# A change to a kernel

A Trainium2 kernel in raw Bass. Each change is traced through the code before it is run; then its result is given, and at the end why.

## The inputs

From the reference program:

~~~python
D_MODEL = 1024
BATCH = 1
SEQ = 512
DEPTH = 2
N_MIXERS = 2
EXPAND = 2
D_INNER = EXPAND * D_MODEL
HEAD_SIZE = 64
N_HEADS = D_INNER // HEAD_SIZE
LORA_DECAY = 64
LORA_A = 64
LORA_V = 32
N_LERP = 6
CONV_WIDTH = 3
N_RWKV = (DEPTH + 1) // 2
N_CONV = DEPTH // 2
RMS_EPS = 1e-6
GN_EPS = 64e-5
L2_EPS = 1e-12
DEPTH_2 = 1
CHUNK = 64
Q_BLOCK = 128
MIX = D_MODEL
W_LRU = MIX // 2
LRU_BLOCKS = 8
LRU_BW = W_LRU // LRU_BLOCKS
LRU_C = 8.0
CONV_A = 4
SB_HEADS = 4
SB_DH = MIX // 4 // SB_HEADS
SB_W = SB_HEADS * SB_DH
DF_HEADS = 4
DF_DV = MIX // 4 // DF_HEADS
DF_DQK = DF_DV // 2
DF_W = DF_HEADS * DF_DV
D_FF = ((8 * D_MODEL // 3 + 255) // 256) * 256
CONV_FF = 3
EPS = 1e-6
IN_SIZES = [W_LRU, W_LRU, SB_W, SB_W, SB_W, DF_W, DF_W, DF_W]
P_IN = sum(IN_SIZES)
_drawn_inputs = setup_inputs
def setup_inputs(seed=0):
    out = dict(first_inputs(seed))
    for name, value in second_inputs(seed + 1).items():
        if name != "x":
            out[name + "_2"] = value
    return out
def setup_inputs(seed=0):
    import zlib
    import numpy as np
    out = dict(_drawn_inputs(seed))
    spreads = {}
    factors = {'a_w1': 3.423,
     'a_w2': 3.43,
     'a_lnw': 3.863,
     'a_lnb': 3.524,
     'norm1_g_2': 3.2,
     'conv_a_b_2': 8.134,
     'b_rgate_2': 34.947,
     'b_igate_2': 32.836,
     'lam_k1_2': 8.0,
     'subln_g_2': 27.882,
     'norm2_g_2': 11.216,
     'conv_ff_b_2': 23.057,
     'final_g_2': 22.881}
    for name, (base, spread) in spreads.items():
        noise = np.random.default_rng([zlib.crc32(name.encode()), seed]).standard_normal(out[name].shape)
        drawn = base * np.exp(spread * noise) if base else spread * noise
        out[name] = __import__('jax').numpy.asarray(drawn.astype(out[name].dtype))
    for name, factor in factors.items():
        out[name] = (out[name] * factor).astype(out[name].dtype)
    return out
~~~

## The kernel

This version passes the check below. Parts that the changes do not touch are left out, as marked.

~~~python
from contextlib import ExitStack
import numpy as np
import concourse.bass as bass
from concourse import mybir
ALU = mybir.AluOpType
ACT = mybir.ActivationFunctionType
AX_X = mybir.AxisListType.X
F32 = mybir.dt.float32
F32R = mybir.dt.float32r
P = 128
T = 512
D = 1024
DC = D // P
DI = 2048
IC = DI // P
HD = 64
# ... lines 17 to 24 left out
FC = DFF // P
PIN = 2560
IN_ORDER = np.r_[0:1536, 1792:2304, 1536:1792, 2304:2560]
LVL = 6
# ... lines 29 to 34 stand in the diff
          ("conv_a_w_2", 4 * LRU), ("conv_a_b_2", LRU), ("b_rgate_2", LRU), ("b_igate_2", LRU), ("lru_lambda_2", LRU),
          ("subln_g_2", P),
          ("norm2_g_2", D), ("conv_ff_w_2", 6 * DFF), ("conv_ff_b_2", 2 * DFF), ("final_g_2", D)]
# ... lines 38 to 46 left out
CCOL = {}
# ... lines 48 to 80 left out
def need(eng, sem, n):
    if isinstance(n, int) and n <= 0:
        return
    eng.wait_ge(sem, n)
def apart(eng):
    eng.nop(nofuse=True)
class Sems:
    def __init__(self, nc, ctx, phase):
        self.nc, self.ctx, self.phase, self.have = nc, ctx, phase, {}
        ctx.callback(self.clear)
    def __call__(self, name):
        if name not in self.have:
            self.have[name] = self.ctx.enter_context(self.nc.semaphore(f"{self.phase}_{name}"))
        return self.have[name]
    def clear(self):
        numbers = sorted(s.num for s in self.have.values())
        first = 0
        for n in range(1, len(numbers) + 1):
            if n == len(numbers) or numbers[n] != numbers[n - 1] + 1:
                self.nc.gpsimd.sem_clear(range(numbers[first], numbers[n - 1] + 1))
                first = n
        self.nc.all_engine_barrier()
def products(pe, out, w_hi, w_lo, x_hi, x_lo, ks, first=True, last=True):
# ... lines 104 to 109 left out
def split_lo(dve, lo, full, hi):
    return dve.tensor_tensor(lo, full, hi.bitcast(F32), ALU.subtract)
def norm_factor(act, S, tag, bank, rstd, eps):
    act.activation(rstd, bank, ACT.Ln, bias=eps).then_inc(S(tag + "_ln"), 1)
    act.wait_ge(S(tag + "_ln"), 1)
    act.activation(rstd, rstd, ACT.Exp, scale=-0.5).then_inc(S(tag + "_rstd"), 1)
def program(nc, ins, out):
    with ExitStack() as top:
        def sbt(ctx, name, shape, dt=F32, side="left"):
            return ctx.enter_context(nc.sbuf_tensor(name, shape, dt, side=side))
        def pair(ctx, name, chunks, side="left"):
            return [sbt(ctx, name + part, [P, chunks, T], F32R, side) for part in ("_hi", "_lo")]
        psum = top.enter_context(nc.psum_tensor("bank", [P, 8, T], F32))
        bank = [psum[:, i, :] for i in range(8)]
# ... lines 124 to 126 left out
        C = {n: con[:, CCOL[n]:CCOL[n] + k] for n, k in CONSTS}
        V = {n: par[:, PCOL[n]:PCOL[n] + k // P] for n, k in PARAMS}
        K = dict(nc=nc, ins=ins, out=out, bank=bank, psum=psum, C=C, V=V, eps=eps, con=con, par=par, sbt=sbt, pair=pair)
# ... lines 130 to 140 stand in the diff
def lerp_phase(K):
    nc, ins, bank, C, V = (K[n] for n in ("nc", "ins", "bank", "C", "V"))
    eps, gate, lerp, hidden, mixpar = (K[n] for n in ("eps", "gate", "lerp", "hidden", "mixpar"))
    RING, JOBS = 2, 4
    N = 2 * IC
    with ExitStack() as ctx:
        S = Sems(nc, ctx, "lerp")
        x = K["sbt"](ctx, "x_in", [P, DC, T])
# ... lines 149 to 152 left out
        raw, w_hi, w_lo = (K["sbt"](ctx, "g_" + n, [P, RING, DC * P], t) for n, t in
# ... lines 154 to 165 left out
        def _(sp):
# ... lines 167 to 170 left out
            for n in range(4):
                two = slice(2 * n, 2 * n + 2)
                sp.dma_start(x[:, two, :], ins["x"][:, two, :]).then_inc(S(f"x{n}"), 16)
            at = CCOL["row_mean"]
            sp.dma_start(K["con"][:, at:at + P], ins["consts"][:, at:at + P]).then_inc(S("row_mean"), 16)
            sp.dma_start(K["par"][:, :], ins["params"]).then_inc(S("param"), 16)
# ... lines 177 to 198 left out
        def _(pool):
# ... lines 200 to 205 left out
                pool.tensor_scalar(mixpar[:, :, n], V[name], a, b, ALU.mult, ALU.add).then_inc(S("mixpar"), 1)
# ... lines 207 to 210 left out
        def _(act):
# ... lines 212 to 218 left out
            def split(n):
                act.wait_ge(S(f"w{n % RING}"), 16 * (n // RING) + 16)
                need(act, S("g_mm"), n - RING + 1)
                act.activation(w_hi[:, n % RING, :], raw[:, n % RING, :], ACT.Copy).then_inc(S("whi"), 1)
# ... lines 223 to 265 left out
        def _(pe):
# ... lines 267 to 269 left out
            def job(n, ks=range(DC)):
# ... lines 271 to 277 left out
                at = n % RING
# ... lines 279 to 307 left out
        def _(dve):
# ... lines 309 to 316 left out
            def split(n):
                dve.wait_ge(S("whi"), n + 1)
                split_lo(dve, w_lo[:, n % RING, :], raw[:, n % RING, :], w_hi[:, n % RING, :]).then_inc(S("wlo"), 1)
# ... lines 320 to 356 left out
            for n in range(N):
# ... lines 358 to 363 left out
                if n < IC:
# ... lines 365 to 367 left out
                    dve.scalar_tensor_tensor(out=gate[:, n, :], in0=thg[:, n % 2, :], scalar=1.0,
                                             in1=bank[2 + n % JOBS][:, :], op0=ALU.add, op1=ALU.mult)\
                        .then_inc(S("gate"), 1)
# ... lines 371 to 385 left out
                            whole(e + 2)
# ... lines 387 to 392 stand in the diff
        wts = {n: [sbt(ctx, f"w_{n}_{part}", [P, DC * P], F32R) for part in ("hi", "lo")] for n in "kv"}
        lora = sbt(ctx, "w_lora2", [P, P])
        kap, bet, kd, vT = (sbt(ctx, n, [P, T]) for n in ("kap", "bet", "kd", "vT"))
        rt, bonus = sbt(ctx, "rt", [P, 2, T]), sbt(ctx, "bonus", [P, 2, T])
# ... lines 397 to 415 left out
        GK, GV = bank[0:2]
# ... lines 417 to 419 left out
        ROT = bank[4:6]
        X = bank[6:8]
        chunks = lambda ap: ap.rearrange("p (n t) -> p n t", t=HD)
        over = lambda ap, n: ap.rearrange("p (o k) -> p o k", o=1).broadcast_to([ap.shape[0], n, ap.shape[1]])
# ... lines 424 to 440 left out
        def _(sp):
            def load(c, p=None):
                need(sp, S("wlo_k"), c)
                sp.dma_start(raw["k"][:, :], ins["w_k"][c]).then_inc(S("w_k"), 16)
                need(sp, S("lora_mm"), 2 * c)
                sp.dma_start(lora[:, :], ins["lora2"][c]).then_inc(S("w_lora"), 16)
                need(sp, S("wlo_v"), 2 * c)
                sp.dma_start(raw["v"][:, :], ins["w_v"][c]).then_inc(S("w_v"), 16)
                need(sp, S("rt"), c)
                need(sp, S("bon"), c)
                sp.dma_start(rraw[:, :], K["r_all"][c]).then_inc(S("r_in"), 16)
            load(0)
# ... lines 453 to 458 stand in the diff
                pool.wait_ge(S("tanh_w"), n + 1)
# ... lines 460 to 482 left out
            pool.memset(decays[:, :, 0:1], 1.0).then_inc(S("ones"), 1)
# ... lines 484 to 489 stand in the diff
                act.wait_ge(S("lora_mm"), 2 * n + 1)
                act.wait_ge(S("chan"), n + 1)
                need(act, S("cum"), n)
                act.activation(ld[:, :], GV[:, :], ACT.Tanh, bias=chan[:, q, 0:1], scale=0.5).then_inc(S("tanh_w"), 1)
            def tanh_rate(n, q):
                act.wait_ge(S("lora_mm"), 2 * n + 2)
                need(act, S("bet"), n)
                act.activation(tha[:, :], GK[:, :], ACT.Tanh, bias=chan[:, q, 1:2], scale=0.5)\
# ... lines 498 to 506 left out
            def keys(n, q):
                act.wait_ge(S("k_mm"), n + 1)
                act.wait_ge(S("chan"), n + 1)
                need(act, S("kap"), n)
                act.activation(kk[:, :], GK[:, :], ACT.Copy, scale=chan[:, q, 4:5]).then_inc(S("kk0"), 1)
                need(act, S("kp"), n)
                need(act, S("bsum_mm"), n)
                act.activation(kraw[:, :], GK[:, :], ACT.Copy).then_inc(S("kraw"), 1)
# ... lines 515 to 517 left out
            def values(n):
                act.wait_ge(S("v_mm"), n + 1)
                need(act, S("bonus"), n)
                need(act, S("turn_mm"), 4 * (n - 1) + 2)
                act.activation(vT[:, :], GV[:, :], ACT.Copy).then_inc(S("vT"), 1)
            def split(n, name):
                act.wait_ge(S("w_" + name), 16 * n + 16)
                need(act, S(name + "_mm"), n)
                act.activation(wts[name][0][:, :], raw[name][:, :], ACT.Copy).then_inc(S("whi_" + name), 1)
# ... lines 527 to 540 left out
            def turned(c, k):
                act.wait_ge(S("turn_mm"), 4 * c + k + 1)
                if k == 0:
                    src = ROT[0][:, :].rearrange("p (b h k) -> p b h k", h=2, k=HD)
                    for j in range(2):
                        act.activation(XK[rows[1 - j], :, 1, 0:HD], src[rows[j], :, 1, :], ACT.Copy, scale=-1.0)
                    act.activation(XK[:, :, 0, 0:HD], src[:, :, 0, :], ACT.Copy, scale=-1.0).then_inc(S("turned"), 1)
# ... lines 548 to 551 left out
            def swapped(c, lv):
# ... lines 553 to 558 left out
                for j in range(2):
                    act.activation(swapT[rows[1 - j], :, :], invT[rows[j], 1, :, :], ACT.Copy).then_inc(S("swap"), 1)
            def outputs(c):
                act.wait_ge(S("y_mm"), c + 1)
                need(act, S("gated"), c)
# ... lines 564 to 593 stand in the diff
                act.wait_ge(S("tkg_mm"), c + 1)
                for h in range(2):
                    act.activation(NTG[:, :, h, :], X[h][:, :].rearrange("p (b t) -> p b t", t=P), ACT.Copy)\
                        .then_inc(S("tkg"), 1)
                if not last:
# ... lines 599 to 608 stand in the diff
            tanh_decay(0, 0)
# ... lines 610 to 613 left out
            split(1, "k")
# ... lines 615 to 623 stand in the diff
                hi, lo = wts[name]
                for j in range(DC):
                    w = slice(j * P, (j + 1) * P)
                    if j == 0:
                        if name == "k":
                            pe.wait_ge(S("wlo_k"), n + 1)
                            need(pe, S("bonus"), n)
# ... lines 631 to 653 left out
            def key_sums(n):
                pe.wait_ge(S("nsq"), n + 1)
                pe.wait_ge(S("tanh_a"), n + 1)
                pe.matmul(GK[:, :], C["head_sum"], nn[:, :], start=True, stop=True).then_inc(S("nn_mm"), 1)
# ... lines 658 to 670 left out
            def turn(c, k):
# ... lines 672 to 675 left out
                src = (kap, vT, bet, kd)[k]
# ... lines 677 to 692 left out
            def up_products(c, lv):
# ... lines 694 to 696 left out
                for b in range(TB):
                    for h in range(2):
                        for j in range(2):
                            right = invT[rows[j], 0, b, :] if h == 0 else swapT[rows[1 - j], b, :]
# ... lines 701 to 716 left out
            def chain(c, i):
# ... lines 718 to 728 left out
                for h in range(2):
                    m = pe.matmul(YS[j][rows[h], cols(b)], st[rows[h], i, :], rh[rows[h], cols(i)],
# ... lines 731 to 745 stand in the diff
                pe.wait_ge(S("bet"), c + 1)
# ... lines 747 to 752 left out
                need(pe, S("phi"), 2 * c)
# ... lines 754 to 791 stand in the diff
                apart(pe)
                for i in range(NCH):
                    b, j = divmod(i, 2)
# ... lines 795 to 801 stand in the diff
                apart(pe)
                for b in range(TB):
                    for h in range(2):
                        for j in range(2):
                            left = invT[rows[j], 0, b, :] if h == 0 else swapT[rows[1 - j], b, :]
# ... lines 807 to 813 stand in the diff
                apart(pe)
# ... lines 815 to 829 left out
                                      start=False, stop=False, skip_group_check=True)
# ... lines 831 to 837 stand in the diff
                    b, j = divmod(i, 2)
# ... lines 839 to 845 left out
            for _ in dense(0, "k", GK):
                pass
# ... lines 848 to 850 left out
            for _ in dense(0, "v", GV):
                pass
# ... lines 853 to 859 stand in the diff
                for name in ("kk0", "tanh_a", "kfac", "bon"):
                    need(dve, S(name), n - 1)
                dve.tensor_copy(chan[:, q, :], mixpar[:, n, 0:6]).then_inc(S("chan"), 1)
            def affines(c):
                need(dve, S("gated"), c)
                dve.tensor_copy(affine[:, :], mixpar[:, c, 6:8]).then_inc(S("aff"), 1)
# ... lines 866 to 870 left out
            def split(n, name, part, parts):
                dve.wait_ge(S("whi_" + name), n + 1)
                at = slice(part * DC * P // parts, (part + 1) * DC * P // parts)
                split_lo(dve, wts[name][1][:, at], raw[name][:, at], wts[name][0][:, at])\
                    .then_inc(S("wlo_" + name), 1)
# ... lines 876 to 884 left out
            def clamp(n):
                dve.wait_ge(S("nn_mm"), n + 1)
                dve.tensor_scalar(nn[:, :], GK[:, :], 1e-24, None, ALU.max).then_inc(S("nclamp"), 1)
# ... lines 888 to 915 left out
            def bonuses(n, p):
# ... lines 917 to 919 left out
                dve.tensor_tensor(bonus[:, p, :], GK[:, :], vT[:, :], ALU.mult).then_inc(S("bonus"), 1)
            def finished(c, p):
# ... lines 922 to 925 left out
                dve.wait_ge(S("bonus"), c + 1)
# ... lines 927 to 929 left out
                dve.scalar_tensor_tensor(out=gate[:, c, :], in0=yv[:, :], scalar=affine[:, 1:2], in1=gate[:, c, :],
                                         op0=ALU.add, op1=ALU.mult).then_inc(S("gated"), 1)
            def masked(dst, src, sem):
                dve.tensor_tensor(dst.rearrange("p b k t -> p b (k t)"), pairs(src), over(C["score_mask"], TB),
                                  ALU.mult).then_inc(S(sem), 1)
            def state(c, q, i):
                dve.wait_ge(S("st_mm"), 7 * c + i)
                b, j = divmod(i - 1, 2)
# ... lines 938 to 943 stand in the diff
                first = isinstance(c, int) and c == 0
# ... lines 945 to 966 left out
                dve.tensor_tensor(both(invT[:, :, :, :]), LA[:, :, :, 0, :].rearrange("p h b k -> p (h b) k"),
                                  over(C["level_first"], 2 * TB), ALU.mult).then_inc(S("inv0"), 1)
# ... lines 969 to 980 left out
                masked_low(1)
# ... lines 982 to 993 stand in the diff
                added(3)
                masked_low(4)
                if not last:
                    clamp(c + 1)
                added(4)
                if not last:
                    decay(c + 1)
                    key_factor(c + 1)
# ... lines 1002 to 1007 stand in the diff
                dve.wait_ge(S("phi_mm"), c + 1)
                for j in range(2):
                    at = slice(2, 7, 2) if j == 0 else slice(1, 6, 2)
                    dve.tensor_tensor(phi[:, at, :], thin(ROT[j][:, half:T])[:, 1 - j:4 - j, :], over(C["eye"], 3),
# ... lines 1012 to 1016 left out
                if not last:
# ... lines 1018 to 1020 left out
# ... lines 1021 to 1026 stand in the diff
            split(0, "v", 0, 2)
# ... lines 1028 to 1041 left out
            run(step)(dve)
# ... lines 1043 to 1055 stand in the diff
    SLOPE = [2.0 ** (-8.0 * (n + 1) / 4) for n in range(4)]
    UNITS, AT = [], {}
    def stage(tag, parts):
# ... lines 1059 to 1065 stand in the diff
    ITEMS = [("x", 0), ("y", 0), ("v", 0), ("w", 0), ("v", 1), ("w", 1),
# ... lines 1067 to 1088 left out
    for i, (kind, n) in enumerate(ITEMS):
        turns += {"g": [("gate", 2 * n + 1), ("gate", 2 * n + 2)], "o": [("half", n + 1)]}.get(
            kind, [("copied", evacuated(i))])
    turn_of = lambda i: sum(2 if kind == "g" else 1 for kind, _ in ITEMS[0:i])
    ORDER = [0, 1, 2, 3, 4, 6, 5, 7]
    stage("out3", [ins["w_out3"][n, :, 4 * P:DC * P] for n in range(DC)])
    stage("up", [ins["w_up"][n, g] for n in range(FC) for g in range(2)])
# ... lines 1096 to 1112 stand in the diff
        lp = sbt(ctx, "lp", [P, 16, 4])
# ... lines 1114 to 1118 left out
        gsub, one = sbt(ctx, "gsub", [P, 1]), sbt(ctx, "one", [P, 1])
# ... lines 1120 to 1126 stand in the diff
        ZAT = [0, 512, 1024, 896]
# ... lines 1128 to 1137 left out
        BANK = (5, 7)
# ... lines 1139 to 1145 left out
        rows = (slice(0, HD), slice(HD, P))
        N = lambda i: T - i * P
        of = lambda pair_: lambda k: (pair_[0][:, k, :], pair_[1][:, k, :])
        OUT = {"out1": (0, of(y), IC, "y1_lo", "b_norm"), "out2": (4, of(y), IC, "y2_lo", "gain2"),
               "out3": (0, lambda k: m(k + 4), 4, "m_lo", "norm2_g_2"),
               "down": (0, lambda k: (ff[0](k), ff[1](k)), FC, "ff_lo", None)}
        SUMS = {"out1": [("plain", 2)], "out2": [("plain", 6), ("next", 7)], "out3": [("plain", 6)],
# ... lines 1153 to 1161 stand in the diff
                if g == AT["conv"]:
                    sp.dma_start(lam[:, :, :],
                                 ins["lam"].rearrange("(o a) b -> o a b", o=1).broadcast_to([P, 4, 32]))\
                        .then_inc(S("lam"), 16)
                    sp.wait_ge(S("wbd0"), 1)
                    for r in range(2):
                        for q in range(2):
                            sp.dma_start(wbd[rows[r], q, :, rows[r]], ins["w_lru"][rows[r], q]).then_inc(S("wbd"), 16)
                    sp.dma_start(dist, ins["distance"][:, DIST[3]:DIST[4]]).then_inc(S("dist"), 16)
            for j in range(DC):
                sp.wait_ge(S("norm_out"), j + 1)
                sp.dma_start(out[:, j, :], x[:, j, :]).then_inc(S("stored"), 16)
            sp.wait_ge(S("stored"), 16 * DC)
        @block.gpsimd
        def _(pool):
# ... lines 1177 to 1186 left out
        def _(pe):
            def ready_order(g):
                return AT["out3"] <= g < AT["up"]
            def unit(g, to, src, ks, start, stop, ready=None):
                pe.wait_ge(S("wlo"), g + 1)
                for i, k in enumerate(ks):
                    if ready:
                        pe.wait_ge(S(ready), k + 1 + (4 if ready == "m_lo" else 0))
                    hi, lo = src(k)
                    tile = ORDER[k + 4] - 4 if ready_order(g) else i
                    whi, wlo = (w[:, g % RING, tile * P:(tile + 1) * P] for w in (w_hi, w_lo))
                    begin, end = start and i == 0, stop and i == len(ks) - 1
                    pe.matmul(to, whi, hi, start=begin, stop=False)
                    pe.matmul(to, whi, lo, start=False, stop=False)
                    last = pe.matmul(to, wlo, hi, start=False, stop=end)
# ... lines 1202 to 1211 stand in the diff
                for name, at in SUMS[tag]:
                    pe.wait_ge(S(f"{tag}_sum_{name}"), DC - 1)
                    pe.matmul(bank[at][:, :], C["row_mean"], sq[name][:, 0, :], start=True, stop=True)\
# ... lines 1215 to 1237 left out
            def between():
                for i, (kind, n) in enumerate(ITEMS):
                    for q in range(2 if kind == "g" else 1):
                        t = turn_of(i) + q
                        to = bank[BANK[t % 2]]
# ... lines 1243 to 1255 left out
                        if kind in "vw":
                            pe.wait_ge(S("wlo"), g + 2)
                            for b in range(2):
                                at = 2 * (kind == "w") + b
                                tk, part = slice(at * P, (at + 1) * P), to[:, 2 * b * P:2 * (b + 1) * P]
                                for k in range(DC):
                                    whi, wlo = (w[:, g % RING:g % RING + 2, k * P:(k + 1) * P] for w in (w_hi, w_lo))
                                    pe.matmul(part, h[0][:, k, tk], whi, start=(k == 0), stop=False)
                                    pe.matmul(part, h[0][:, k, tk], wlo, start=False, stop=False)
                                    last = pe.matmul(part, h[1][:, k, tk], whi, start=False, stop=(k == DC - 1))
# ... lines 1266 to 1273 left out
                        ks, src = (range(4), m) if kind == "o" else (range(DC), of(h))
                        for k in ks:
# ... lines 1276 to 1278 left out
                            whi, wlo = (w[:, g % RING, k * P:(k + 1) * P] for w in (w_hi, w_lo))
                            pe.matmul(to[:, :], whi, hi, start=(k == 0), stop=False)
                            pe.matmul(to[:, :], whi, lo, start=False, stop=False)
                            last = pe.matmul(to[:, :], wlo, hi, start=False, stop=(k == len(ks) - 1))
# ... lines 1283 to 1285 left out
            def attention():
                steps = between()
                def fill(n, s_):
                    for _ in range(STEPS[n][s_]):
                        next(steps)
# ... lines 1291 to 1299 left out
                for n in range(4):
# ... lines 1301 to 1316 left out
                    for i in range(TB - 1, -1, -1):
                        at = ZAT[i]
# ... lines 1319 to 1376 left out
            totals("down")
# ... lines 1378 to 1384 stand in the diff
                need(act, S("used"), g - RING + 1)
                act.activation(w_hi[:, g % RING, 0:width], raw[:, g % RAW, 0:width], ACT.Copy).then_inc(S("whi"), 1)
            def out_stage(tag, step, extra_work=None):
                for n in range(DC):
                    for u_ in range(per(tag)):
                        split(AT[tag] + per(tag) * n + u_ + RING)
                    act.wait_ge(S(tag + "_added"), n + 1)
                    gain = OUT[tag][4]
                    if gain:
                        act.activation(h[0][:, n, :], x[:, n, :], ACT.Copy, scale=gains(gain, n))\
                            .then_inc(S(f"h{step}_hi"), 1)
# ... lines 1396 to 1403 left out
            def factor(tag, name, to):
                (at,) = [b for s, b in SUMS[tag] if s == name]
                act.wait_ge(S(f"{tag}_total_{name}"), 1)
                act.activation(rs[:, to, :], bank[at][:, :], ACT.Ln, bias=eps[:, 0:1]).then_inc(S(tag + "_ln"), 1)
# ... lines 1408 to 1501 left out
            def attention():
# ... lines 1503 to 1508 left out
                for n in range(4):
# ... lines 1510 to 1534 left out
                    act.activation(mixed[hp, 4 + n // 2, :], bank[6][hp, :], ACT.Copy).then_inc(S("sb_out"), 1)
# ... lines 1536 to 1538 left out
                    act.activation(do[hp, :], bank[6][op, :], ACT.Copy).then_inc(S("do"), 1)
# ... lines 1540 to 1552 left out
            def up_stage():
                for n in range(FC):
                    g = AT["up"] + 2 * n + RING
                    for q in range(2):
# ... lines 1557 to 1560 left out
                        at = FC * q + n
                        act.wait_ge(S("z"), 2 * n + q + 1)
                        need(act, S("ff"), n)
                        act.activation(uu[:, q, :], z[:, q, :], ACT.Identity, bias=V["conv_ff_b_2"][:, at:at + 1],
                                       scale=V["conv_ff_w_2"][:, 4 * FC + at:4 * FC + at + 1]).then_inc(S("u0"), 1)
                        if q == 0:
                            act.wait_ge(S("tap1"), 2 * n + 1)
# ... lines 1568 to 1581 stand in the diff
            in_stage()
# ... lines 1583 to 1587 left out
            act.activation(rs[:, 0, :], rs[:, 0, :], ACT.Exp, scale=-0.5).then_inc(S("down_rstd"), 1)
# ... lines 1589 to 1595 stand in the diff
                split_lo(dve, w_lo[:, g % RING, 0:width], raw[:, g % RAW, 0:width], w_hi[:, g % RING, 0:width])\
                    .then_inc(S("wlo"), 1)
            def out_stage(tag, step, extra_work=None):
                at, _, _, _, gain = OUT[tag]
                U = per(tag)
                for n in range(DC):
                    g = AT[tag] + U * n
# ... lines 1603 to 1613 stand in the diff
                        dve.wait_ge(S(f"h{step}_hi"), n + 1)
                        dve.scalar_tensor_tensor(out=h[1][:, n, :], in0=x[:, n, :], scalar=gains(gain, n),
                                                 in1=h[0][:, n, :].bitcast(F32), op0=ALU.mult, op1=ALU.subtract)\
                            .then_inc(S(f"h{step}_lo"), 1)
                    if n:
                        for name, _ in SUMS[tag]:
# ... lines 1620 to 1624 left out
            def conv_stage():
                tap = lambda j, n: V["b_conv"][:, j * IC + n:j * IC + n + 1]
                for n in range(IC):
# ... lines 1628 to 1632 left out
                    dve.wait_ge(S("used"), g + 1)
# ... lines 1634 to 1637 left out
                    dve.wait_ge(S("used"), g + 2)
# ... lines 1639 to 1819 left out
            def attention():
                for n in range(4):
                    behind(n, 0)
                    for b in range(TB):
                        some = pr[:, :, DIST[b]:DIST[b + 1]]
# ... lines 1825 to 1875 left out
            def diagonal(t, done):
                mask = C["before"].rearrange("p (o t) -> p o t", o=1).broadcast_to([P, 2, P])
                for at, step in ((0, 512), (896, 128)):
                    two = t[:, at:at + 2 * step].rearrange("p (j t) -> p j t", j=2)[:, :, 0:P]
                    dve.tensor_tensor(two, two, mask, ALU.mult).then_inc(S(done), 1)
            def up_stage():
                for n in range(FC):
                    g = AT["up"] + 2 * n
                    for q in range(2):
                        at = FC * q + n
# ... lines 1886 to 1889 left out
                        dve.wait_ge(S("used"), g + q + 1)
# ... lines 1891 to 1910 left out
                                             op1=ALU.mult).then_inc(S("ff"), 1)
# ... lines 1912 to 1924 stand in the diff
            in_stage()
# ... lines 1926 to 1949 left out
    o["w_out1"] = tiles(a["a_w_out"][0])
# ... lines 1951 to 1962 left out
def kernel(**inputs):
# ... lines 1964 to 1967 left out
    ins = {n: nc.dram_tensor(f"in_{n}", a.shape, F32, kind="ExternalInput").ap() for n, a in arrays.items()}
# ... lines 1969 to 1973 left out
~~~

## The check

Each version is built for the chip and then run in the instruction-level simulator with its race detector on. The run must end, and the outputs must be finite and agree with the reference within bounds. A version can fail by a data race, a semaphore race, a deadlock, NaN or inf, wrong values, a read of memory that it has not written, or a refusal by the build. The simulator fills memory that was never written with NaN and refuses most reads of bytes that still belong to an earlier tile.

## Change 1, to the kernel above

~~~diff
--- before.py
+++ after.py
@@ -29,6 +29,8 @@
 FAR = 1e30
 DIST = [0, 1 * P, 3 * P, 6 * P, 10 * P]
 LN2 = 0.6931471805599453
+RAW, RING = 2, 4
+SPLIT_DONE, LOADED = 6, 8
 LAM_INIT = 0.8 - 0.6 * float(np.exp(0.0))
 PARAMS = [("a_norm", D), ("a_mu", 6 * D), ("a_w0", DI), ("a_a0", DI), ("a_kk", DI), ("a_ka", DI), ("a_rk", DI),
           ("a_lnw", DI), ("a_lnb", DI), ("b_norm", D), ("b_conv", 3 * DI), ("final_norm", D), ("norm1_g_2", D),
@@ -130,11 +132,19 @@
         with ExitStack() as right:
             gate = K["gate"] = sbt(right, "gate", [P, IC, T], side="right")
             K["gate_at"] = nc.sbuf_top
+            K["mixpar"] = sbt(right, "mixpar", [P, IC, 8])
+            K["dense"] = Sems(nc, right, "dense")
+            K["ring_at"] = at = -(-nc.sbuf_base // 32) * 32
+            K["ring"] = [nc.alloc_sbuf_tensor_at(n, [P, k, DC * P], d, offset=at + 4 * DC * P * f) for n, k, f, d in
+                         (("raw", RAW, 0, F32), ("w_hi", RING, RAW, F32R), ("w_lo", RING, RAW + RING, F32R))]
+            K["y"] = [nc.alloc_sbuf_tensor_at(n, [P, IC, T], F32R, offset=a) for n, a in
+                      (("y_hi", at + 4 * DC * P * (RAW + 2 * RING)), ("y_lo", K["gate_at"]))]
+            out1 = [ins["w_out1"][n, :, k * P:(k + DC) * P] for n in range(DC) for k in range(0, IC, DC)]
+            K["out1"] = [out1[0], out1[2], out1[1], out1[3]] + out1[4:]
             with ExitStack() as left:
                 K["lerp"] = {n: pair(left, f"lerp_{n}", DC) for n in "kv"}
                 K["r_all"] = nc.dram_tensor("r_all", (IC, P, T), F32).ap()
                 K["hidden"] = sbt(left, "hidden", [P, T])
-                K["mixpar"] = sbt(left, "mixpar", [P, IC, 8])
                 lerp_phase(K)
                 rwkv_phase(K)
             dense_phase(K)
@@ -387,6 +397,8 @@
 def rwkv_phase(K):
     nc, ins, bank, psum, C, V = (K[n] for n in ("nc", "ins", "bank", "psum", "C", "V"))
     eps, gate, lerp, hidden, mixpar, sbt = (K[n] for n in ("eps", "gate", "lerp", "hidden", "mixpar", "sbt"))
+    out_raw, out_hi, out_lo = K["ring"]
+    y, D = K["y"], K["dense"]
     with ExitStack() as ctx:
         S = Sems(nc, ctx, "mix")
         raw = {n: sbt(ctx, f"w_{n}", [P, DC * P]) for n in "kv"}
@@ -453,6 +465,10 @@
             load(1)
             with sp.Fori(2, IC) as c:
                 load(c)
+            sp.wait_ge(S("k_mm"), IC)
+            for g in range(LOADED):
+                need(sp, D("wlo"), g - RAW + 1)
+                sp.dma_start(out_raw[:, g % RAW, :], K["out1"][g]).then_inc(D(f"w{g % RAW}"), 16)
         @block.gpsimd
         def _(pool):
             def prepare(n, p):
@@ -484,6 +500,10 @@
             prepare(0, 0)
             chunk_ends(0, 0)
             run(step)(pool)
+            for k in range(IC - 1):
+                pool.wait_ge(D("y1_hi"), k + 1)
+                pool.tensor_tensor(y[1][:, k, :], gate[:, k, :], y[0][:, k, :].bitcast(F32), ALU.subtract)\
+                    .then_inc(D("y1_lo"), 1)
         @block.scalar
         def _(act):
             def tanh_decay(n, q):
@@ -564,30 +584,54 @@
                 y_banks = psum[:, 2:4, 0:half].rearrange("p j (b t) -> p b j t", t=HD)
                 act.activation(parity(yc[:, :]), y_banks, ACT.Copy).then_inc(S("y"), 1)
                 act.activation(parity(yv[:, :]), y_banks, ACT.Square).then_inc(S("ysq"), 1)
+            def out_split(g):
+                act.wait_ge(D(f"w{g % RAW}"), 16 * (g // RAW) + 16)
+                need(act, D("used"), g - RING + 1)
+                act.activation(out_hi[:, g % RING, :], out_raw[:, g % RAW, :], ACT.Copy).then_inc(D("whi"), 1)
+            def y_whole(*ks):
+                for k in ks:
+                    act.wait_ge(S("gated"), k + 1)
+                    act.activation(y[0][:, k, :], gate[:, k, :], ACT.Copy).then_inc(D("y1_hi"), 1)
             def step(c, p=None):
                 last = isinstance(c, int) and c == IC - 1
                 first = isinstance(c, int) and c == 0
                 q = c % 2 if p is None else p
                 swapped(c, 0)
                 turned(c, 0)
+                if last:
+                    y_whole(5)
                 swapped(c, 1)
+                if last:
+                    y_whole(6)
                 swapped(c, 2)
                 turned(c, 1)
                 if not last:
                     keys(c + 1, 1 - q)
+                else:
+                    out_split(2)
+                    y_whole(7)
                 swapped(c, 3)
                 turned(c, 2)
                 if not last:
                     tanh_decay(c + 1, 1 - q)
                     tanh_rate(c + 1, 1 - q)
+                else:
+                    y_whole(8)
                 turned(c, 3)
+                if last:
+                    out_split(3)
+                    y_whole(9)
                 if not first:
                     outputs(c - 1)
+                if last:
+                    y_whole(10)
                 swapped(c, 4)
                 act.preload_act_table_set("natural_log")
                 act.wait_ge(S("mv_mm"), c + 1)
                 for h, from_ in enumerate((ROT[1], GV)):
                     act.activation(XK[:, :, h, HD:P], thin(from_[:, 0:half]), ACT.Copy).then_inc(S("mv"), 1)
+                if last:
+                    y_whole(11, 12, 13)
                 swapped(c, LV)
                 logs(None if first else c - 1, None if last else c + 1)
                 roots(None if first else c - 1, None if last else c + 1)
@@ -599,10 +643,20 @@
                     exps(c + 1)
                 if more(c):
                     split(c + 2, "k")
+                elif not last:
+                    out_split(0)
+                else:
+                    y_whole(14)
+                    out_split(4)
                 if not last:
                     values(c + 1)
                 if more(c):
                     split(c + 2, "v")
+                elif not last:
+                    act.wait_ge(S("v_mm"), IC)
+                    y_whole(0, 1)
+                    out_split(1)
+                    y_whole(2, 3, 4)
             split(0, "k")
             split(0, "v")
             keys(0, 0)
@@ -615,9 +669,11 @@
             values(0)
             split(1, "v")
             run(step)(act)
+            out_split(5)
             outputs(IC - 1)
             logs(IC - 1, None)
             roots(IC - 1, None)
+            y_whole(IC - 1)
         @block.tensor
         def _(pe):
             def dense(n, name, out):
@@ -731,15 +787,41 @@
                                   start=False, stop=True, skip_group_check=True)
                 if i == NCH - 1:
                     m.then_inc(S("y_mm"), 1)
+            def projected(n, k, done=False):
+                g, w = n + 2 * (k // DC), slice(k % DC * P, (k % DC + 1) * P)
+                pe.wait_ge(D("wlo"), g + 1)
+                pe.wait_ge(*((D("y1_lo"), k + 1) if k < IC - 1 else (D("y1_last"), 1)))
+                if k == 0:
+                    if n == 0:
+                        pe.wait_ge(S("bonus"), IC)
+                    else:
+                        pe.wait_ge(S("mv"), 2 * IC)
+                to = (GK, GV)[n][:, :]
+                pe.matmul(to, out_hi[:, g, w], y[0][:, k, :], start=(k == 0), stop=False)
+                yield
+                pe.matmul(to, out_hi[:, g, w], y[1][:, k, :], start=False, stop=False)
+                yield
+                m = pe.matmul(to, out_lo[:, g, w], y[0][:, k, :], start=False, stop=(k == IC - 1))
+                if k % DC == DC - 1:
+                    m.then_inc(D("used"), 1)
+                yield
+            def projection():
+                for n in range(2):
+                    for k in range(IC - 2):
+                        yield from projected(n, k)
+                for k in (IC - 2, IC - 1):
+                    for n in range(2):
+                        yield from projected(n, k)
+            project = projection()
             def step(c, p=None):
                 q = c % 2 if p is None else p
                 last = isinstance(c, int) and c == IC - 1
                 first = isinstance(c, int) and c == 0
                 keys = iter(()) if last else dense(c + 1, "k", GK)
                 values = iter(()) if last else dense(c + 1, "v", GV)
-                def fill(some, k):
-                    for _ in range(k):
-                        next(some, None)
+                def fill(some, k, late=0):
+                    for _ in range(late if last else k):
+                        next(project if last else some, None)
                 def states(i):
                     if not first:
                         chain(c - 1, i)
@@ -754,38 +836,44 @@
                 need(pe, S("rh"), c)
                 apart(pe)
                 scores(kd, ROT, q).then_inc(S("mk_mm"), 1)
-                fill(keys, 11)
+                fill(keys, 11, 3)
                 low_products(c, 0)
                 states(1)
-                fill(keys, 3)
+                fill(keys, 3, 3)
                 up_products(c, 0)
                 states(2)
                 turn(c, 0)
-                fill(keys, 3)
+                fill(keys, 3, 3)
                 low_products(c, 1)
                 states(3)
-                fill(keys, 3)
+                fill(keys, 3, 3)
                 up_products(c, 1)
                 states(4)
                 turn(c, 1)
-                fill(keys, 1)
+                fill(keys, 1, 3)
                 low_products(c, 2)
                 states(5)
-                fill(keys, 3)
+                fill(keys, 3, 3)
                 up_products(c, 2)
                 states(6)
                 turn(c, 2)
                 if not last:
                     low_rank(c + 1)
+                else:
+                    fill(keys, 0, 3)
                 low_products(c, 3)
                 states(7)
                 turn(c, 3)
+                fill(keys, 0, 3)
                 up_products(c, 3)
                 if not last:
                     key_sums(c + 1)
+                else:
+                    fill(keys, 0, 3)
                 low_products(c, 4)
                 mixed_values(c)
                 up_products(c, 4)
+                fill(keys, 0, 3)
                 if not first:
                     variances(c - 1)
                 need(pe, S("ysq"), c)
@@ -795,7 +883,7 @@
                     for h in range(2):
                         pe.matmul(YS[j][rows[h], cols(b)], tok["v"][rows[j], b, rows[h]], MK[rows[j], h, b, 1, :],
                                   start=(b == 0), stop=False, skip_group_check=True)
-                fill(values, 2)
+                fill(values, 2, 3)
                 pe.wait_ge(S("mv"), 2 * c + 2)
                 pe.wait_ge(S("inv"), inv_count(c, LV))
                 pe.wait_ge(S("swap"), 2 * (LV + 1) * (c + 1))
@@ -807,7 +895,7 @@
                             m = pe.matmul(X[h][rows[j], b * P:(b + 1) * P], left, XK[rows[j ^ h], b, h, :],
                                           start=True, stop=True)
                 m.then_inc(S("tkg_mm"), 1)
-                fill(values, 12)
+                fill(values, 12, 9)
                 pe.wait_ge(S("tkg"), 2 * c + 2)
                 if not first:
                     pe.wait_ge(S("yln"), c)
@@ -831,7 +919,7 @@
                 m.then_inc(S("y_own"), 1)
                 if not last:
                     bonus_sums(c + 1)
-                fill(values, 2)
+                fill(values, 2, 3)
                 pe.wait_ge(S("y_own"), c + 1)
                 apart(pe)
                 for i in range(NCH - 1):
@@ -853,7 +941,11 @@
             run(step)(pe)
             for i in range(1, NCH):
                 chain(IC - 1, i)
+                for _ in range(4):
+                    next(project)
             variances(IC - 1)
+            for _ in project:
+                pass
         @block.vector
         def _(dve):
             def channels(n, q):
@@ -938,6 +1030,12 @@
                 dve.tensor_scalar(st[:, i, :], STATE[j][:, cols(b)], ends[:, q, i - 1:i], None, ALU.mult)\
                     .then_inc(S("st"), 1)
             both = lambda t: t.rearrange("p h b k -> p (h b) k")
+            def out_split(g):
+                dve.wait_ge(D("whi"), g + 1)
+                if g == 2:
+                    dve.wait_ge(S("v_mm"), IC)
+                split_lo(dve, out_lo[:, g % RING, :], out_raw[:, g % RAW, :], out_hi[:, g % RING, :])\
+                    .then_inc(D("wlo"), 1)
             def step(c, p=None):
                 q = c % 2 if p is None else p
                 last = isinstance(c, int) and c == IC - 1
@@ -982,12 +1080,16 @@
                 states(4)
                 if not last:
                     split(c + 1, "v", 0, 2)
+                else:
+                    out_split(1)
                 added(1)
                 states(5)
                 masked_low(2)
                 states(6)
                 if not last:
                     split(c + 1, "v", 1, 2)
+                else:
+                    out_split(2)
                 added(2)
                 states(7)
                 masked_low(3)
@@ -1002,6 +1104,8 @@
                     bonus_products(c + 1, 1 - q)
                     normed(c + 1)
                     rated(c + 1)
+                else:
+                    out_split(3)
                 if not first:
                     affines(c - 1)
                     finished(c - 1, 1 - q)
@@ -1021,6 +1125,8 @@
                     decayed_keys(c + 1)
                 if more(c):
                     split(c + 2, "k", 0, 1)
+                elif not last:
+                    out_split(0)
                 if not last:
                     bonuses(c + 1, 1 - q)
             split(0, "k", 0, 1)
@@ -1043,13 +1149,16 @@
             for i in range(2, NCH):
                 state(IC - 1, 1, i)
             affines(IC - 1)
+            out_split(4)
+            out_split(5)
             finished(IC - 1, 1)
+            dve.wait_ge(D("y1_hi"), IC)
+            split_lo(dve, y[1][:, IC - 1, :], gate[:, IC - 1, :], y[0][:, IC - 1, :]).then_inc(D("y1_last"), 1)
 def inv_count(c, lv):
     return LVL * c + lv + 1
 def dense_phase(K):
     nc, ins, out, bank, psum, C, V, sbt, gate, eps = (K[n] for n in ("nc", "ins", "out", "bank", "psum", "C", "V",
                                                                      "sbt", "gate", "eps"))
-    RAW, RING = 2, 4
     LRUCH = 4
     GELU = float(np.sqrt(2.0 / np.pi))
     SB_SCALE, DF_SCALE = 64 ** -0.5, 32 ** -0.5
@@ -1059,7 +1168,7 @@
         AT[tag] = len(UNITS)
         UNITS.extend(parts)
     cut = lambda w, kt: [w[n, :, k * P:min(k + DC, kt) * P] for n in range(DC) for k in range(0, kt, DC)]
-    stage("out1", cut(ins["w_out1"], IC))
+    stage("out1", K["out1"])
     stage("conv", [ins["w_conv"][n, j] for n in range(IC) for j in range(4)])
     stage("out2", cut(ins["w_out2"], IC))
     HEAD = [8, 10, 12, 14]
@@ -1096,17 +1205,18 @@
     stage("down", cut(ins["w_down"], FC))
     LAST = len(UNITS)
     with ExitStack() as ctx:
-        S = Sems(nc, ctx, "dense")
-        x = sbt(ctx, "x", [P, DC, T])
-        raw = sbt(ctx, "raw", [P, RAW, DC * P])
-        w_hi, w_lo = (sbt(ctx, "w" + n, [P, RING, DC * P], F32R) for n in ("_hi", "_lo"))
+        S = K["dense"]
+        raw, w_hi, w_lo = K["ring"]
         def place(name, chunks):
             at = -(-nc.sbuf_base // 32) * 32
             return sbt(ctx, name, [P, chunks, T]), at
         def over(name, at, chunk, chunks, dt=F32R):
             return nc.alloc_sbuf_tensor_at(name, [P, chunks, T], dt, offset=at + 4 * T * chunk)
+        _, ring_at = place("ring", 2 * (RAW + 2 * RING))
+        room, room_at = place("room", 35)
+        assert (ring_at, room_at) == (K["ring_at"], K["ring_at"] + 4 * DC * P * (RAW + 2 * RING))
+        x = sbt(ctx, "x", [P, DC, T])
         zone, zone_at = place("zone", 2 * DC)
-        room, room_at = place("room", 35)
         gate_at = K["gate_at"]
         rs = sbt(ctx, "rs", [P, 2, T])
         gain2 = sbt(ctx, "gain2", [P, DC])
@@ -1120,7 +1230,7 @@
         block = ctx.enter_context(nc.Block())
         flat = lambda a, n: room[:, a // T:-(-(a + n) // T), :].rearrange("p n t -> p (n t)")[:, a % T:a % T + n]
         h = [over("h_hi", zone_at, 0, DC), over("h_lo", zone_at, DC, DC)]
-        y = [over("y_hi", room_at, 0, IC), over("y_lo", gate_at, 0, IC)]
+        y = K["y"]
         sq = {"plain": room[:, 20:22, :], "next": room[:, 22:24, :], "final": zone[:, 0:2, :]}
         u, cu, cv, th, gg, sg, full = (room[:, 28 + n, :] for n in range(7))
         proj, mixed, vals, xy = room[:, 0:DC, :], gate[:, 0:DC, :], gate[:, DC:DC + TB, :], gate[:, DC + TB:IC, :]
@@ -1153,9 +1263,12 @@
                 "down": [("final", 7)]}
         gains = lambda name, n: (gain2 if name == "gain2" else V[name])[:, n:n + 1]
         per = lambda tag: -(-OUT[tag][2] // DC)
+        wide = lambda tag: 4 if tag == "out1" else 2
         @block.sync
         def _(sp):
-            for g in range(LAST):
+            for j in range(0, DC, 2):
+                sp.dma_start(x[:, j:j + 2, :], ins["x"][:, j:j + 2, :]).then_inc(S(f"x{j}"), 16)
+            for g in range(LOADED, LAST):
                 need(sp, S("wlo"), g - RAW + 1)
                 width = UNITS[g].shape[-1]
                 sp.dma_start(raw[:, g % RAW, 0:width], UNITS[g]).then_inc(S(f"w{g % RAW}"), 16)
@@ -1202,10 +1315,10 @@
                 last.then_inc(S("used"), 1)
             def out_stage(tag):
                 at, src, kt, ready, _ = OUT[tag]
-                for n in range(DC):
-                    need(pe, S(tag + "_added"), n - 1)
+                for n in range(2 if tag == "out1" else 0, DC):
+                    need(pe, S(tag + "_added"), n + 1 - wide(tag))
                     for u_ in range(per(tag)):
-                        unit(AT[tag] + per(tag) * n + u_, bank[at + n % 2][:, :], src,
+                        unit(AT[tag] + per(tag) * n + u_, bank[at + n % wide(tag)][:, :], src,
                              range(u_ * DC, min(u_ * DC + DC, kt)), u_ == 0, u_ == per(tag) - 1,
                              ready if n == 0 else None)
             def totals(tag):
@@ -1378,7 +1491,7 @@
         @block.scalar
         def _(act):
             def split(g):
-                if g >= LAST:
+                if g >= LAST or g < SPLIT_DONE:
                     return
                 width = UNITS[g].shape[-1]
                 act.wait_ge(S(f"w{g % RAW}"), 16 * (g // RAW) + 16)
@@ -1568,14 +1681,6 @@
                             act.activation(uth, uu[:, 0, :], ACT.Tanh, scale=0.5).then_inc(S("uth"), 1)
                     act.wait_ge(S("ff"), n + 1)
                     act.activation(ff[0](n), ufull, ACT.Copy).then_inc(S("ff_hi"), 1)
-            for g in range(2):
-                split(g)
-                for k in range(g * DC, (g + 1) * DC):
-                    act.activation(y[0][:, k, :], gate[:, k, :], ACT.Copy).then_inc(S("y1_hi"), 1)
-                if g == 0:
-                    act.dma_start(x[:, :, :], ins["x"]).then_inc(S("x"), 16)
-            for g in range(2, RING):
-                split(g)
             out_stage("out1", 1)
             conv_stage()
             out_stage("out2", 2, small_parameters)
@@ -1589,7 +1694,7 @@
         @block.vector
         def _(dve):
             def split(g):
-                if g >= LAST:
+                if g >= LAST or g < SPLIT_DONE:
                     return
                 width = UNITS[g].shape[-1]
                 dve.wait_ge(S("whi"), g + 1)
@@ -1603,11 +1708,11 @@
                     for u_ in range(U - 1):
                         split(g + u_ + RING)
                     dve.wait_ge(S("used"), g + U)
-                    if tag == "out1" and n == 0:
-                        dve.wait_ge(S("x"), 16)
+                    if tag == "out1" and n % 2 == 0:
+                        dve.wait_ge(S(f"x{n}"), 16)
                     if tag == "out3":
                         dve.wait_ge(S("x4"), n + 1)
-                    dve.tensor_tensor(x[:, n, :], x[:, n, :], bank[at + n % 2][:, :], ALU.add)\
+                    dve.tensor_tensor(x[:, n, :], x[:, n, :], bank[at + n % wide(tag)][:, :], ALU.add)\
                         .then_inc(S(tag + "_added"), 1)
                     split(g + U - 1 + RING)
                     if gain:
@@ -1912,13 +2017,6 @@
                     dve.wait_ge(S("ff_hi"), n + 1)
                     split_lo(dve, ff[1](n), ufull, ff[0](n)).then_inc(S("ff_lo"), 1)
             dve.tensor_tensor(gain2[:, :], V["final_norm"], V["norm1_g_2"], ALU.mult).then_inc(S("gain2"), 1)
-            for g in range(2):
-                split(g)
-                for k in range(g * DC, (g + 1) * DC):
-                    dve.wait_ge(S("y1_hi"), k + 1)
-                    split_lo(dve, y[1][:, k, :], gate[:, k, :], y[0][:, k, :]).then_inc(S("y1_lo"), 1)
-            for g in range(2, RING):
-                split(g)
             out_stage("out1", 1)
             conv_stage()
             out_stage("out2", 2, small_parameters)
~~~

### Trace

1. Hunks in order.
 - Constants `RAW, RING = 2, 4` and `SPLIT_DONE, LOADED = 6, 8` become global.
 - `program`: `mixpar` and semaphore set `K["dense"]` move to `right`. The ring (raw, w_hi, w_lo) and `y` get fixed addresses. Four `out1` tiles are reordered.
 - `rwkv_phase`: SP preloads 8 tiles. Pool writes `y[1]` for chunks 0 to 14. ACT gains `out_split` and `y_whole`. PE gains `projected` into GK and GV. DVE gains `out_split` and `y1_last`.
 - `dense_phase`: reuses ring, `y` and semaphores. `x` is loaded by four SP DMAs on `x0`, `x2`, `x4`, `x6`. `out1` rotates over banks 0 to 3, and the old prologue is removed.

2. Addresses. The ring is 4·1024·10 = 40 KiB from `ring_at`, over lerp k_hi (0-16), k_lo (16-32) and v_hi (32-48). Raw is 0-8, w_hi 8-24, w_lo 24-40. Does preloading destroy live lerp data? `sp.wait_ge(S("k_mm"), IC)` precedes the DMAs, covering k. w_lo slots 2 and 3 lie in v_hi, and DVE has `if g == 2: dve.wait_ge(S("v_mm"), IC)`. That closes it.

3. `y_hi` starts at 40 KiB, 2 KiB a chunk: chunks 0-11 over v, 12 over `hidden` (64-66), 13-15 over the raw k and v buffers. ACT waits `S("v_mm"), IC` before `y_whole(0, 1)`. Chunk 12 comes in step 15, after `tanh_rate(15)` waited `lora_mm` 32. The raw weights were split before those products could finish. `y_lo` lies over `gate` chunk for chunk. Pool overwrites chunk k after `y1_hi` k+1, and ACT waited `gated` k+1 before that. Ordered.

4. Tile order. `K["out1"]` is (n0,k0), (n1,k0), (n0,k8), (n1,k8), and `g = n + 2 * (k // DC)` gives 0, 1, 2, 3 for the same pairs. `used` rises at n0 k7, n1 k7, n0 k15, n1 k15, thus in g order. `out_split(4)` needs `used` 1 and `out_split(5)` needs 2. These protect slots 0 and 1.

5. Can PE stall in step 15? The late fills issue three products each: k0 after `scores`, k1 after `low_products(0)`, up to k4 before `low_products(2)`. ACT finishes y 0 to 4 at the end of step 14. k5 needs `y_whole(5)`, placed after `turned(c, 0)`; k6 follows `swapped(c, 1)`; k7 comes before `swapped(c, 3)`. k8 needs `wlo` 3, from DVE `out_split(2)` before `added(2)`; its ACT half follows `swapped(c, 2)`, fed by `added(1)`. k9 comes after `up_products(c, 4)`, later than `y_whole(9)`. k10 needs `y_whole(10)`, which precedes `swapped(c, 4)`. k11 to k13 follow `tkg_mm`. No cycle appears in the printed lines. Pool produces `y1_lo` after its own step 15, whose body is left out.

6. Banks. n=0 waits `bonus` 16 before GK. Products through the nine-product fill are 30 + 3 + 9 = 42, exactly n=0 for k0 to k13. n=1 then starts and waits `mv` 32, already required before that fill. The tail has 84 + 12 = 96 products; `for _ in project` empties it. k15 waits `y1_last`, produced after `finished(15)`. No stall there. Which bank `variances` writes is left out.

7. Dense counts. ACT and DVE skip g < 6 and SP starts at 8. The raw semaphores persist, so `16 * (g // RAW) + 16` remains right. `out1` uses banks 0-3 with `need(pe, S("out1_added"), n - 3)`. The total goes to bank 2, but PE waits sum 7, later than the n=6 read of bank 2. Closed.

8. Semaphore names in the persistent dense set. SP now runs `sp.dma_start(x[:, j:j + 2, :], ...).then_inc(S(f"x{j}"), 16)` for j = 0, 2, 4, 6. At j = 4 that is `S("x4")`. The context of the same `out_stage` still has `if tag == "out3": dve.wait_ge(S("x4"), n + 1)`. `Sems.__call__` returns one semaphore for one name, so both uses share it. Before the change the load used `S("x")`.

9. Values. At `out1` n=4 DVE waits `x4` ≥ 16, which the DMA meets. From there `x4` is at least 16. At `out3` the thresholds are 1, 2, ..., 8. Every one is below 16, so all eight waits are met by the load alone. Does another line reset `x4`? The only printed clear is `Sems.clear`, at the end of `right`. The wait therefore no longer orders anything.

10. What did it order? The next instruction is `dve.tensor_tensor(x[:, n, :], x[:, n, :], bank[...], ALU.add)`, a read and write of chunk n. The old threshold n + 1 follows a per-chunk producer finishing residual chunk n before `out3` adds to it. That producer is in left-out lines, so its engine is unseen. The remaining printed guard, `used`, orders PE's products and not directly that work on `x`. So the producer's access and the addition lose this edge. Another path, such as through `m_lo`, could still order them; the printed lines do not settle it.

11. Would this be a semaphore race instead? The `out1` wait for 16 comes before attention and thus plausibly before the other increments, and the later thresholds are met unambiguously by the DMA. The damage falls on the bytes of `x`. No deadlock follows, since the waits only become weaker.

12. Forecast. The overlays, tile order, bank reuse and fills close on the printed lines. The shared name `x4` leaves the `out3` waits satisfied on every schedule. The likely first failure is an unordered access to `x` between the `x4` producer and DVE's `out3` addition. Doubt remains over hidden ordering by another semaphore.

Verdict before the run: it fails with a data race (chance of passing: 17 in 100).

### Result

The version passed the check.

## Why change 1 passed

A near version failed with a semaphore race:

~~~text
SemaphoreRace: DVE (I-13687) increments semaphore 158:dense_y1_lo from 15 to 16 and is not ordered after PE (I-11828)'s wait for it >= 15, which can be met by Pool (I-2022) (incremented it to 15) and also by this update: on hardware the wait may pass after either.
~~~

From that version to this one:

~~~diff
--- before.py
+++ after.py
@@ -632,5 +632,5 @@
                     act.activation(XK[:, :, h, HD:P], thin(from_[:, 0:half]), ACT.Copy).then_inc(S("mv"), 1)
                 if last:
-                    y_whole(11)
+                    y_whole(11, 12, 13)
                 swapped(c, LV)
                 logs(None if first else c - 1, None if last else c + 1)
@@ -647,5 +647,5 @@
                     out_split(0)
                 else:
-                    y_whole(12, 13, 14)
+                    y_whole(14)
                     out_split(4)
                 if not last:
@@ -791,5 +791,5 @@
                 g, w = n + 2 * (k // DC), slice(k % DC * P, (k % DC + 1) * P)
                 pe.wait_ge(D("wlo"), g + 1)
-                pe.wait_ge(D("y1_lo"), k + 1)
+                pe.wait_ge(*((D("y1_lo"), k + 1) if k < IC - 1 else (D("y1_last"), 1)))
                 if k == 0:
                     if n == 0:
@@ -1037,8 +1037,4 @@
                 split_lo(dve, out_lo[:, g % RING, :], out_raw[:, g % RAW, :], out_hi[:, g % RING, :])\
                     .then_inc(D("wlo"), 1)
-            def y_lows(*ks):
-                for k in ks:
-                    dve.wait_ge(D("y1_hi"), k + 1)
-                    split_lo(dve, y[1][:, k, :], gate[:, k, :], y[0][:, k, :]).then_inc(D("y1_lo"), 1)
             def step(c, p=None):
                 q = c % 2 if p is None else p
@@ -1157,5 +1153,6 @@
             out_split(5)
             finished(IC - 1, 1)
-            y_lows(IC - 1)
+            dve.wait_ge(D("y1_hi"), IC)
+            split_lo(dve, y[1][:, IC - 1, :], gate[:, IC - 1, :], y[0][:, IC - 1, :]).then_inc(D("y1_last"), 1)
 def inv_count(c, lv):
     return LVL * c + lv + 1
~~~

The easiest place to break is the low half of `y`. Pool writes chunks 0 to 14 and increments `y1_lo`; DVE writes chunk 15. Chunk 15 has its own semaphore: DVE ends with `.then_inc(D("y1_last"), 1)` and PE waits `(D("y1_lo"), k + 1) if k < IC - 1 else (D("y1_last"), 1)`.

In the near version `y_lows(IC - 1)` made DVE increment `y1_lo` too. The message names that pair: DVE's step from 15 to 16 is not ordered after PE's wait for 15, which Pool's increment or DVE's could meet. DVE waited only for `y1_hi` 16, not for Pool. Had DVE counted before Pool's fifteenth increment, PE could have read chunk 14 too early (not run). The rule behind the message: an increment that a wait does not count, but that could also meet it, must be ordered after that wait or after the increments that it counts.

`y1_lo` now stops at 15, and nothing printed waits for 16: dense `out1` starts at n=2 and passes `ready if n == 0 else None`. PE has already waited for `y1_last` by then. The ring and `y_hi` overlays hold through the `k_mm` and `v_mm` waits for `IC`, and `y_lo` over `gate` holds through `y1_hi`.

On a chip. No chip run of this version is shown, and a pass in the simulator leaves that open.

The trace in hindsight. Steps 8 and 9 read the counts rightly, and step 10 left the order open; step 12 and the verdict went wrong. The name clash is real: `.then_inc(S(f"x{j}"), 16)` at j = 4 lifts `x4` to 16, above the `out3` thresholds 1 to 8. Step 12 then treated a weakened wait as a missing order, without a printed pair of accesses to `x` that it left unordered. The retained chain was printed: DVE waits `used`, and PE's first `out3` group waits `m_lo`. The run reported no race there; likely such a chain orders the earlier work.

Step 6 met `y1_last` but asked only about a stall. Listing who increments `y1_lo` would have shown Pool alone, with DVE on its own semaphore. No step checked that no consumer waits for `y1_lo` 16.

Step 6 also calls 96 products "the tail"; 96 is the whole projection. Of these, 45 are issued in step 15 and 28 between the `chain` calls, leaving 23.

To carry over. When two engines split the production of one buffer, list every increment that can meet each wait, and give a part its own semaphore if its increment is ordered neither after a wait that does not count it nor after the increments that this wait counts. Before calling a weakened wait a data race, name the two accesses and check the waits that remain.
